# A change to a kernel

A Trainium2 kernel in Tile for eight cores. Each change is traced through the code before it is run; then its result is given, and at the end why.

## The inputs

From the reference program:

~~~python
D_MODEL = 1024
BATCH = 1
SEQ = 512
DEPTH = 2
CHUNK = 64
N_META = 16
SSM_GROUP = 16
SSM_GROUPS = D_MODEL // SSM_GROUP
SSM_STATE = 64
SSM_DT_MIN = 1e-3
SSM_DT_MAX = 1e-1
N_HEADS = 16
N_KV_HEADS = 4
HEAD_DIM = 64
Q_PER_KV = N_HEADS // N_KV_HEADS
WINDOW = 128
WINDOW_CHUNKS = WINDOW // CHUNK
QKV_DIM = (N_HEADS + 2 * N_KV_HEADS) * HEAD_DIM
D_FF = -(-8 * D_MODEL // (3 * 256)) * 256
RMS_EPS = 1e-5
NEG_INF = -1e30
kernel_name = "interleaved_s5_swa_sink_hybrid"
_drawn_inputs = setup_float32
def setup_float32(seed: int = 0) -> dict:
    key = jax.random.key(0)
    ks = jax.random.split(key, 24)
    n_ssm = (DEPTH + 1) // 2
    n_att = DEPTH // 2
    f32 = jnp.float32
    nrm = lambda k, shape, s: jax.random.normal(k, shape, f32) * s
    n_idx = jnp.arange(SSM_STATE, dtype=f32)
    return {
        "x": nrm(ks[0], (BATCH, SEQ, D_MODEL), 1.0),
        "meta_tokens": nrm(ks[1], (N_META, D_MODEL), 1.0),
        "ln_mix": 1.0 + nrm(ks[2], (DEPTH, D_MODEL), 0.02),
        "ln_ffn": 1.0 + nrm(ks[3], (DEPTH, D_MODEL), 0.02),
        "ssm_lam_re": -0.5 + nrm(ks[4], (n_ssm, SSM_GROUPS, SSM_STATE), 0.01),
        "ssm_lam_im": math.pi * n_idx[None, None, :] + nrm(ks[5], (n_ssm, SSM_GROUPS, SSM_STATE), 0.01),
        "ssm_log_dt": jax.random.uniform(ks[6], (n_ssm, SSM_GROUPS), f32,
                                         minval=math.log(SSM_DT_MIN), maxval=math.log(SSM_DT_MAX)),
        "ssm_b_re": nrm(ks[7], (n_ssm, SSM_GROUPS, SSM_STATE, SSM_GROUP), (2 * SSM_GROUP) ** -0.5),
        "ssm_b_im": nrm(ks[8], (n_ssm, SSM_GROUPS, SSM_STATE, SSM_GROUP), (2 * SSM_GROUP) ** -0.5),
        "ssm_c_re": nrm(ks[9], (n_ssm, SSM_GROUPS, SSM_GROUP, SSM_STATE), SSM_STATE ** -0.5),
        "ssm_c_im": nrm(ks[10], (n_ssm, SSM_GROUPS, SSM_GROUP, SSM_STATE), SSM_STATE ** -0.5),
        "ssm_d": nrm(ks[11], (n_ssm, D_MODEL), 1.0),
        "ssm_w_glu_a": nrm(ks[12], (n_ssm, D_MODEL, D_MODEL), D_MODEL ** -0.5),
        "ssm_w_glu_b": nrm(ks[13], (n_ssm, D_MODEL, D_MODEL), D_MODEL ** -0.5),
        "attn_w_qkv": nrm(ks[14], (n_att, D_MODEL, QKV_DIM), D_MODEL ** -0.5),
        "attn_b_qkv": nrm(ks[15], (n_att, QKV_DIM), 0.02),
        "attn_sinks": nrm(ks[16], (n_att, N_HEADS), 0.5),
        "attn_w_o": nrm(ks[17], (n_att, N_HEADS * HEAD_DIM, D_MODEL), (N_HEADS * HEAD_DIM) ** -0.5),
        "attn_b_o": nrm(ks[18], (n_att, D_MODEL), 0.02),
        "ffn_w_gate": nrm(ks[19], (DEPTH, D_MODEL, D_FF), D_MODEL ** -0.5),
        "ffn_w_up": nrm(ks[20], (DEPTH, D_MODEL, D_FF), D_MODEL ** -0.5),
        "ffn_w_down": nrm(ks[21], (DEPTH, D_FF, D_MODEL), D_FF ** -0.5),
        "ln_f": 1.0 + nrm(ks[22], (D_MODEL,), 0.02),
    }
def setup_float32(seed=0):
    import zlib
    import numpy as np
    out = dict(_drawn_inputs(seed))
    spreads = {}
    factors = {'ln_mix': 5.061,
     'ln_ffn': 2.93,
     'ssm_lam_re': 64.0,
     'attn_b_qkv': 2.863,
     'attn_sinks': 64.0,
     'attn_b_o': 19.821,
     'ln_f': 7.964}
    for name, (base, spread) in spreads.items():
        noise = np.random.default_rng([zlib.crc32(name.encode()), seed]).standard_normal(out[name].shape)
        drawn = base * np.exp(spread * noise) if base else spread * noise
        out[name] = __import__('jax').numpy.asarray(drawn.astype(out[name].dtype))
    for name, factor in factors.items():
        out[name] = (out[name] * factor).astype(out[name].dtype)
    return out
def setup_inputs():
    return {k: jnp.asarray(v).astype(jnp.bfloat16) for k, v in setup_float32(0).items()}
~~~

## The kernel

This version passes the check below. Parts that the changes do not touch are left out, as marked.

~~~python
import math
import concourse.bass as bass
from concourse import mybir
ALL = ("core_a", "core_b", "hbm")
G8 = [list(range(8))]
BF = mybir.dt.bfloat16
F32 = mybir.dt.float32
HF = mybir.dt.float16
AF = mybir.ActivationFunctionType
OP = mybir.AluOpType
AX = mybir.AxisListType
D = 1024
T = 8
NCH = 66
TOK = ((0, 144), (144, 128), (272, 128), (400, 128))
DF = 352
EPS = 1e-5
MAGIC = 12582912.0
NS = 3
class Bank:
    def __init__(self, shape, dt, name):
        self.shape, self.dt, self.name, self.t = shape, dt, name, None
    def __call__(self):
        return self.t
class Op:
    pass
class Sched:
    LAT = 0.13
    ENGS = ("IN", "PE", "ACT", "DVE", "POOL", "SP")
    def __init__(self, psp):
        self.psp, self.ops, self.writer, self.readers, self.m = psp, [], {}, {}, 0
# ... lines 32 to 124 left out
    def emit(self):
# ... lines 126 to 136 left out
        Sched.last = order
        done, loads = [], []
        print("planned", end, how)
        for op in order:
            for b in op.banks:
                if b.t is None:
                    b.t = self.psp.tile(b.shape, b.dt, name=b.name, tag=f"bank{bank[b]}")
            op.ins = op.fn()
            if op.eng == "SP":
                gate = [d for d in done if d.end <= op.start]
                if gate:
                    self.hold(op.ins, max(gate, key=lambda d: d.end).ins)
                if len(loads) >= 3:
                    self.hold(op.ins, loads[-3])
                loads.append(op.ins)
            elif op.eng in ("PE", "ACT", "DVE") and op.ins is not None:
                done.append(op)
def input_shard_spec():
    return {
        "x": (None, None, ALL),
        "meta_tokens": (None, ALL),
# ... lines 158 to 175 left out
    }
def bc(ap, axis, n):
    ap = ap.unsqueeze(axis)
    shape = list(ap.shape)
    shape[axis] = n
    return ap.to_broadcast(shape)
def kernel(tc, ins, outs):
    nc = tc.nc
    from contextlib import ExitStack
    with ExitStack() as st:
        sb = st.enter_context(tc.sbuf_pool(name="sb", bufs=1))
        ps = st.enter_context(tc.psum_pool(name="ps", bufs=1))
        build(tc, nc, ins, outs[0], sb, ps)
def build(tc, nc, ins, out, sb, psp):
    pe, ve, ac, po, sy = nc.tensor, nc.vector, nc.scalar, nc.gpsimd, nc.sync
    def S(shape, dt, name):
        return sb.tile(shape, dt, name=name)
    def X(shape, dt, name, tag):
        return sb.tile(shape, dt, name=name, tag=tag)
    def tt(eng, o, a, b, op):
        return eng.tensor_tensor(out=o, in0=a, in1=b, op=op)
    def ts(eng, o, a, s1, s2, op0, op1=OP.bypass):
        return eng.tensor_scalar(out=o, in0=a, scalar1=s1, scalar2=s2, op0=op0, op1=op1)
    def stt(o, a, s, b, op0, op1):
        return ve.scalar_tensor_tensor(out=o, in0=a, scalar=s, in1=b, op0=op0, op1=op1)
    def act(o, i, f, **k):
        return ac.activation(out=o, in_=i, func=f, **k)
    def mm(o, l, r, start, stop):
        return pe.matmul(o, l, r, start=start, stop=stop)
    xs = S([NCH, T, 128], BF, "xs")
    lam = S([8, 2, 2, 64], BF, "lam")
# ... lines 207 to 211 left out
    AGP = "R p f -> S p R f"
    sy.dma_start(out=lam[:, 0], in_=bc(ins["ssm_lam_re"][0], 1, 2))
    sy.dma_start(out=lam[:, 1], in_=bc(ins["ssm_lam_im"][0], 1, 2))
    sy.dma_start(out=xs[2:NCH], in_=ins["x"][0].rearrange("(c t) d -> c t d", t=T))
    ac.dma_start(out=ldt[:], in_=ins["ssm_log_dt"][0].partition_broadcast(128))
    ac.dma_start(out=xs[0:2], in_=ins["meta_tokens"].rearrange("(c t) d -> c t d", t=T))
    for i, nm in enumerate(("ssm_b_re", "ssm_b_im")):
        sy.dma_start(out=braw[64 * i:64 * i + 64], in_=ins[nm][0].rearrange("g n p -> n g p"))
# ... lines 220 to 230 left out
    lnf = S([32, D], BF, "lnf")
    col = lambda ap: ap.unsqueeze(1)
    pid = sy.partition_id()
    kvo = (pid // 2) * 64
    wide = S([128, 240], BF, "wide")
    po.memset(wide[:], 1.0)
    po.affine_select(out=wide[:], in_=wide[:], pattern=[[-1, 240]], compare_op=OP.is_equal,
                     fill=0.0, base=0, channel_multiplier=1)
    ident = wide[:, 0:128]
    kt = S([128, 16], F32, "kt")
    po.iota(kt[:, 0:8], pattern=[[-1, 8]], base=7, channel_multiplier=0, allow_small_or_imprecise_dtypes=True)
    po.iota(kt[:, 8:16], pattern=[[1, 8]], base=1, channel_multiplier=0, allow_small_or_imprecise_dtypes=True)
    for l in range(2):
        ve.memset(wgu[l][:, :, :, DF:384], 0.0)
        ve.memset(wdn[l][96:128, 2], 0.0)
    halfpi = S([128, 1], F32, "halfpi")
    ve.memset(halfpi[:], math.pi / 2)
    epst = S([128, 1], F32, "epst")
    ve.memset(epst[:], EPS)
    nsgn = S([128, 1], F32, "nsgn")
    ve.memset(nsgn[0:64], 1.0)
    ve.memset(nsgn[64:128], -1.0)
    onec = S([128, 1], BF, "onec")
    ve.memset(onec[:], 1.0 / D)
    one8 = S([8, 128], BF, "one8")
    ve.memset(one8[:], 1.0)
    blk = S([128, 128], BF, "blk")
    po.memset(blk[:], 1.0 / D)
    po.affine_select(out=blk[:], in_=blk[:], pattern=[[-16, 8], [0, 16]], compare_op=OP.is_ge,
                     fill=0.0, base=0, channel_multiplier=1)
    po.affine_select(out=blk[:], in_=blk[:], pattern=[[16, 8], [0, 16]], compare_op=OP.is_ge,
                     fill=0.0, base=15, channel_multiplier=-1)
    JT = S([128, 128], BF, "JT")
    po.memset(JT[:], 0.0)
    ve.tensor_copy(JT[64:128, 0:64], ident[64:128, 64:128])
    ve.tensor_copy(JT[0:64, 64:128], ident[0:64, 0:64])
    ve.tensor_scalar(out=JT[64:128, 0:64], in0=JT[64:128, 0:64], scalar1=-1.0, scalar2=None, op0=OP.mult, op1=OP.bypass)
    id16 = S([128, 128], HF, "id16")
    ve.tensor_copy(id16[:], ident)
    kr = S([128, NCH], F32, "kr")
    po.iota(kr[:], pattern=[[8, NCH]], base=-8, channel_multiplier=0, allow_small_or_imprecise_dtypes=True)
    skm = S([128, 16], F32, "skm")
    ve.tensor_copy(skm[:], ident[:, 112:128])
    colf = S([128, 8], F32, "colf")
    def hold(dma, ins):
        tc.add_manual_dep(dma.ins, ins.ins.name, mybir.DependencyInfo(mybir.DependencyClass.Sync, mybir.DependencyReason.DATA),
                          reason="paces the loads between the exchanges")
    o = Sched(psp)
    o.hold = hold
    cnt = [0]
    def Bk(shape, dt, name):
        cnt[0] += 1
        return Bank(shape, dt, f"{name}_{cnt[0]}")
    cPE = lambda n: 0.00052 * n + 0.005
    cA = lambda n: 0.09 + 0.00085 * n
    cD = lambda n: 0.07 + 0.00105 * n
    cD2 = lambda n: 0.07 + 0.00053 * n
    cP = lambda n: 0.1 + 0.0018 * n
    cX = lambda n: 0.0057 * n + 0.05
    def mms(out, pairs, ncol, outs, ins):
        def go():
            ps_, o_ = pairs(), out()
            for i, (l, r) in enumerate(ps_):
                last = mm(o_, l, r, i == 0, i == len(ps_) - 1)
            return last
        o("PE", ncol, outs, ins, go)
    def table(name, cost=1.28):
        o("ACT", cost, ["tab"], [], lambda: ac.preload_act_table_set(name))
    for k_, t_ in (("lam", 3.0), ("ldt", 2.8), ("xs", 4.2), ("braw", 5.0), ("rows", 6.5), ("craw", 6.0)):
        o("IN", t_, [k_], [], lambda: None)
    after = []
    def load(key, dma, dst, src, cost=0.5):
        o("SP", cost, [key], list(after), lambda: sy.dma_start(out=dst, in_=src), dma=dma)
    def load_rows(key, dst, src, dma, step=4):
        for k0 in range(0, 8, step):
            load((key, k0), dma * step / 8, dst[:, k0:k0 + step, 0:src.shape[2]], src[:, k0:k0 + step])
    kp = lambda ap: ap.rearrange("(k p) f -> p k f", p=128)
    keys8 = lambda key: [(key, 0), (key, 4)]
    wqkv = kp(ins["attn_w_qkv"][0])
    bqkv = ins["attn_b_qkv"][0].unsqueeze(1)
    def load_cols():
        for i, nm, l in ((0, "ln_ffn", 0), (1, "ln_mix", 1), (2, "ln_ffn", 1)):
            load(("cols", i), 0.06, cols[:, i:i + 1], col(ins[nm][l]))
        load(("cols", 3), 0.06, cols[:, 3:4], bqkv[bass.ds(pid * 128, 128)])
        for j in range(2):
            h = slice(64 * j, 64 * j + 64)
            load(("cols", 4, j), 0.06, cols[h, 4:5], bqkv[bass.ds(kvo + 1024 + 256 * j, 64)])
            load(("cols", 7, j), 0.06, cols[h, 7:8], ins["attn_sinks"][0:1, j:j + 1].to_broadcast([64, 1]))
        load(("cols", 6), 0.06, cols[:, 6:7], col(ins["attn_b_o"][0]))
    colkeys = [("cols", i) for i in (0, 1, 2, 3, 6)] + [("cols", i, j) for i in (4, 7) for j in range(2)]
    def load_gu(l):
        for i, nm in enumerate(("ffn_w_gate", "ffn_w_up")):
            load_rows(("wgu", l, i), wgu[l][:, i], kp(ins[nm][l]), 2.17)
    def load_dn(l):
        for i in range(2):
            load(("wdn", l, i), 0.8, wdn[l][:, i], ins["ffn_w_down"][l, 128 * i:128 * i + 128])
        load(("wdn", l, 2), 0.6, wdn[l][0:96, 2], ins["ffn_w_down"][l, 256:352])
    def loads1():
        after[:] = ["ss0"]
        for i, nm in enumerate(("ssm_w_glu_a", "ssm_w_glu_b")):
            load_rows(("wglu", i), wglu[:, i], kp(ins[nm][0]), 1.46)
        load_cols()
        load_gu(0)
        load_dn(0)
    def loads2():
        after[:] = [("X1", NM - 1)]
        load_rows("wq", wq[:], wqkv[:, :, bass.ds(pid * 128, 128)], 1.46)
        for j in range(2):
            load_rows(("wkv", j), wkv[:, :, j], wqkv[:, :, bass.ds(kvo + 1024 + 256 * j, 64)], 0.73)
        load_rows("wo", wo[:], kp(ins["attn_w_o"][0]), 1.46)
        load_gu(1)
        load_dn(1)
        load("lnf", 0.2, lnf[:], ins["ln_f"][:].partition_broadcast(32))
    NM = len(TOK)
    NT = [n for _, n in TOK]
    M0 = [16 if t == 0 else 0 for t, _ in TOK]
    NR = [n - z for n, z in zip(NT, M0)]
    CH = ((0, 34), (34, 32))
    NC = len(CH)
    part_of = [0 if t < 272 else 1 for t, _ in TOK]
    TRIG = "silu_and_others"
    LNEXP = "natural_log_exp_and_others"
    GELU = "gelu_apprx_tanh_and_others"
# ... lines 354 to 366 left out
    def ltr():
        for i in range(2):
            pe.transpose(plam()[:, i], lam[:, i], wide[0:8, 0:8])
# ... lines 370 to 372 left out
    o("DVE", 0.08, ["lim"], [plam], lambda: ve.tensor_copy(lim[:], plam()[:, 1]))
# ... lines 374 to 388 left out
    o("DVE", 0.4, [("xg", 1)], ["xs"], lambda: ve.tensor_copy(xg[:, 4:8], xv[:, 4:8]))
    def xtr(h):
        for g in range(4 * h, 4 * h + 4):
            pe.transpose(xT()[:, g], xg[:, g].rearrange("c t p -> c (t p)"), wide[0:NCH, 0:NCH])
# ... lines 393 to 401 left out
    def ssx():
        with tc.collective(replica_groups=G8, shared_outs=[ss0g[:]], sems=1, stream="s0_0") as cc:
            inc = cc.remote_dma_broadcast_einops(ss0g[:], ss0[:], remote_sem=cc.sems[0], repeat=AGP)
            cc.wait_inc(cc.sems[0], inc, acquire=[ss0g[:]])
# ... lines 406 to 409 left out
    def qs():
        tt(ve, den[:], lre[:], lre[:], OP.mult)
        tt(ve, t0[:], lim[:], lim[:], OP.mult)
        tt(ve, den[:], den[:], t0[:], OP.add)
        ve.reciprocal(den[:], den[:])
        tt(ve, qre[:], lre[:], den[:], OP.mult)
        tt(ve, qim[:], lim[:], den[:], OP.mult)
# ... lines 417 to 421 left out
    def cfun():
        nim = Lim[:, :, 8]
        ts(ve, nre[:], Lre[:, :, 8], -1.0, None, OP.add)
        tt(ve, t1[:], nim, qim[:], OP.mult)
        tt(ve, t2[:], nim, qre[:], OP.mult)
        tt(ve, cre[:], nre[:], qre[:], OP.mult)
        tt(ve, cim[:], nre[:], qim[:], OP.mult)
        tt(ve, cre[:], cre[:], t1[:], OP.add)
        tt(ve, cim[:], t2[:], cim[:], OP.subtract)
# ... lines 431 to 433 left out
    def ffun():
        cr, ci = bc(cre[:], 2, 8), bc(cim[:], 2, 8)
        lr, li = Lre[:, :, 0:8], Lim[:, :, 0:8]
        tt(ve, Fre[:], lr, cr, OP.mult)
        tt(ve, f3[:], li, ci, OP.mult)
        tt(ve, Fim[:], lr, ci, OP.mult)
        tt(ve, f4[:], li, cr, OP.mult)
        tt(ve, Fre[:], Fre[:], f3[:], OP.subtract)
        tt(ve, Fim[:], Fim[:], f4[:], OP.add)
    o("DVE", 1.0, ["F"], ["c"], ffun)
    gain = rows[:, 0].rearrange("p (g c) -> p g c", g=8)
    BA = S([128, 8, 16], F32, "BA")
    BB = S([128, 8, 16], F32, "BB")
# ... lines 447 to 451 left out
    CA = S([128, 8, 16], F32, "CA")
    CB = S([128, 8, 16], F32, "CB")
    C16 = S([128, 8, 16], HF, "C16")
    def ctr():
        for i in range(2):
            pe.transpose(pc()[:, i], craw[:, 2 * i:2 * i + 2].rearrange("p a n -> p (a n)"), ident)
# ... lines 458 to 462 left out
    def dgf():
        tt(po, dgk[:], rows[:, 0].rearrange("p (g c) -> p g c", g=8), rows[:, 1].rearrange("p (g c) -> p g c", g=8), OP.mult)
        tt(po, dgk[:], dgk[:], bc(skm[:], 1, 8), OP.mult)
# ... lines 466 to 478 left out
        def wtr(pw=pw, hf=hf):
            for i in range(4):
                g = hf * 4 + i
                mm(pw()[:, i], W1[:, g].rearrange("n t p -> n (t p)"), ident, True, False)
                mm(pw()[:, i], W2[:, g].rearrange("n t p -> n (t p)"), ident, False, True)
        o("PE", 0.6, [pw], [("W1", hf), ("W2", hf)], wtr)
        o("ACT", cA(512), [("Wst", hf)], [pw], lambda pw=pw, gs=gs: ac.copy(Wst[:, gs], pw()[:]))
        o("DVE", cD(256), [("Wsw", hf, 0)], [pw], lambda pw=pw, gs=gs: ve.tensor_copy(Wsw[:, gs, 0:64], pw()[:, :, 64:128]))
        o("ACT", cA(256), [("Wsw", hf, 1)], [pw],
          lambda pw=pw, gs=gs: ac.mul(out=Wsw[:, gs, 64:128], in_=pw()[:, :, 0:64], mul=-1.0))
        def kfun(hf=hf):
            for i in range(4):
                g = hf * 4 + i
                mm(pg()[:, g], W1[:, g].rearrange("n t p -> n (t p)"), C16[:, g], True, False)
                mm(pg()[:, g], W2[:, g].rearrange("n t p -> n (t p)"), C16[:, g], False, True)
# ... lines 494 to 496 left out
    M = S([128, 8, T, 16], HF, "M")
    for hf in range(2):
        pm = Bk([128, 4, 8, 16], F32, "pm")
        def mfun(hf=hf, pm=pm):
            for i in range(4):
                t = hf * 4 + i
                mm(pm()[:, i], wide[:, 16 * (7 - t):16 * (7 - t) + 128], K16[:], True, True)
# ... lines 504 to 506 left out
            o("DVE", cD(512), [("M", hf)], [pm], lambda pm=pm, tsl=tsl: ve.tensor_copy(M[:, :, tsl], pm()[:].rearrange("p t g c -> p g t c")))
# ... lines 508 to 526 left out
    WD = [n + 1 if m < NC - 1 else n for m, (_, n) in enumerate(CH)]
# ... lines 528 to 537 left out
    o("DVE", 0.6, ["rs0"], ["ss0g"],
      lambda: ve.tensor_reduce(out=rs0[:], in_=ss0g[:].rearrange("p r c -> p c r"), axis=AX.X, op=OP.add))
    o("ACT", 0.15, ["rs0"], ["rs0", "tab"], lambda: act(rs0[:], rs0[:], AF.Ln, bias=epst[:]))
    o("ACT", 0.15, ["rs0"], ["rs0", "tab"], lambda: act(rs0[:], rs0[:], AF.Exp, scale=-0.5))
    for m in range(NC):
        sl = slice(CH[m][0], CH[m][0] + CH[m][1])
# ... lines 544 to 548 left out
    def ssm(m):
        o.m = m * NM // NC
        c0, n = CH[m]
        wd = WD[m]
# ... lines 553 to 556 left out
        def pin(p, w):
            for g in range(8):
                mm(p()[:, g], w[:, g], u[:, g, c0:c0 + wd - 1], True, True)
        o("PE", 0.3, [p1], wk_ + [("u", m)], lambda: pin(p1, Wst))
        o("PE", 0.3, [p2], wk2_ + [("u", m)], lambda: pin(p2, Wsw))
        cst, snt = cs[:, :, c0:c0 + wd], sn[:, :, c0:c0 + wd]
        b = X([128, 8, wd], F32, f"b{m}", f"X2{m}" if m else "X40")
        b2 = X([128, 8, wd - 1], F32, f"b2{m}", f"X3{m}")
        s = S([128, 8, wd], F32, f"s{m}")
        w = 8 * (wd - 1)
        o("DVE", cD(w), [("b", m)], [p1, "cs"], lambda: tt(ve, b[:, :, 1:wd], p1()[:], cst[:, :, 1:wd], OP.mult))
        o("DVE", cD(w), [("b2", m)], [p2, "sn"], lambda: tt(ve, b2[:], p2()[:], snt[:, :, 1:wd], OP.mult))
        o("DVE", cD(w), [("b", m)], [("b", m), ("b2", m)], lambda: tt(ve, b[:, :, 1:wd], b[:, :, 1:wd], b2[:], OP.add))
        if m == 0:
            o("DVE", 0.08, [("b0", m)], [], lambda: ve.memset(b[:, :, 0:1], 0.0))
        else:
            pc_, sp = carry[0], carry[1]
            o("DVE", 0.08, [("b0", m)], [("s", m - 1)], lambda: ve.tensor_copy(b[:, :, 0:1], sp[:, :, pc_:pc_ + 1]))
        fl = lambda t_: t_[:].rearrange("p g c -> p (g c)")
        o("DVE", 0.1 + 0.0021 * 8 * wd, [("s", m)], [("b", m), ("b0", m), ("rate", m)],
          lambda: ve.tensor_tensor_scan(out=fl(s), data0=fl(rate[m]), data1=fl(b), initial=0.0, op0=OP.mult, op1=OP.add))
        if len(carry) < 2:
            carry.append(None)
# ... lines 580 to 585 left out
        psv = Bk([128, 8, n], F32, "psv")
        mms(lambda: psv()[:], lambda: [(ident, q1[:]), (JT[:], q2[:])], 2 * cPE(8 * n), [psv], [("q1", m), ("q2", m)])
        o("ACT", cA(8 * n), [("sv", m)], [psv], lambda: ac.copy(sv[:], psv()[:]))
        gl = S([n, T, 8, 16], HF, f"gl{m}")
        for k in range(2):
            py = Bk([n, 4, T, 16], F32, "py")
            def yfun(py=py, k=k):
                for i in range(4):
                    g = k * 4 + i
                    mm(py()[:, i], u[:, g, c0:c0 + n], M[:, g], True, False)
                    mm(py()[:, i], sv[:, g], E1[:, g], False, False)
                    mm(py()[:, i], sv[:, g], E2[:, g], False, True)
            o("PE", 1.1, [py], [("u", m), ("M", 0), ("M", 1), ("sv", m), "E1", ("E2", k)], yfun)
            o("ACT", cA(512), [("gl", m, k)], [py, "tab"],
              lambda py=py, k=k: act(gl[:, :, k * 4:k * 4 + 4].rearrange("p t g c -> p g t c"), py()[:], AF.Gelu_apprx_tanh))
        pt = Bk([128, T, n], HF, "pt")
        def gtr():
            for t in range(T):
                pe.transpose(pt()[:, t], gl[:, t], id16[0:n, 0:n])
        o("PE", 0.5, [pt], [("gl", m, 0), ("gl", m, 1)], gtr)
        gsend[m] = S([128, n, T], HF, f"gs{m}")
        o("DVE", cD(8 * n), [("gs", m)], [pt], lambda: ve.tensor_copy(gsend[m][:], pt()[:].rearrange("p t c -> p c t")))
    h0 = S([128, NCH, T], BF, "h0")
    def resid0():
        o.m = 0
        hT = Bk([128, T, NCH], BF, "hT")
        def htr():
            for t in range(T):
                pe.transpose(hT()[:, t], xs[:, t], wide[0:NCH, 0:NCH])
        o("PE", 0.5, [hT], ["xs"], htr)
        o("ACT", cA(528), ["h0"], [hT], lambda: ac.copy(h0[:], hT()[:].rearrange("p t c -> p c t")))
    nsend = [0] * NM
    def exchange(m, dst, src, pat, how, outs, ins, n):
        def go():
            nsend[m] += 1
            with tc.collective(replica_groups=G8, shared_outs=[dst()], sems=1, stream=f"s{m}_{nsend[m] % NS}") as cc:
                inc = cc.remote_dma_broadcast_einops(dst(), src(), remote_sem=cc.sems[0], **{how: pat})
                cc.wait_inc(cc.sems[0], inc, acquire=[dst()])
        o("POOL", 0.15, outs, ins, go, dma=cX(n))
    def TB(shape, dt, name, tag=None):
        t = X(shape, dt, name, tag) if tag else S(shape, dt, name)
        return t
    kT = S([128, 528], HF, "kT")
    vT = S([128, 528], HF, "vT")
    vm = S([16, 64], HF, "vm")
    sink = colf[:, 7:8]
    qb = []
    for m in range(NM):
        qb.append(S([128, NR[m] // 64, 128], HF, f"qb{m}"))
        po.memset(qb[m][:], 0.0)
    selp = S([128, 48], HF, "selp")
    po.memset(selp[:], 0.0)
    self32 = S([128, 16], F32, "self32")
    ve.tensor_reduce(out=self32[:], in_=ident.rearrange("k (r p) -> k p r", r=8), axis=AX.X, op=OP.add)
    ve.tensor_copy(selp[:, 16:32], self32[:])
    vpid = ve.partition_id()
    gt_ = [S([128, 3, NT[m]], F32, f"gt{m}") for m in range(NM)]
    th_ = [S([128, 3, NT[m]], F32, f"th{m}") for m in range(NM)]
    G = lambda m: (gt_[m], ("gt", m))
    TH = lambda m: (th_[m], ("th", m))
    h1, h2, h3, hg, sg, R_, a_ = ([None] * NM for _ in range(7))
    def sigmoid(e, ek, x, xk, n):
        o("ACT", cA(n), [ek], [xk, "tab"], lambda: act(e, x, AF.Exp, scale=-1.0))
        o("ACT", cA(n), [ek], [ek], lambda: act(e, e, AF.Ln, bias=1.0))
        o("ACT", cA(n), [ek], [ek], lambda: act(e, e, AF.Exp, scale=-1.0))
    gg_ = [None] * NC
    def send_g(m):
        n = 8 * CH[m][1]
        gg_[m] = gg = S([128, 8, n], HF, f"gg{m}")
        exchange(o.m, lambda: gg[:], lambda: gsend[m][:].rearrange("p c t -> p (c t)"), AGP, "repeat", [("GG", m)], [("gs", m)], n)
    def glu(m):
        o.m = m
        t0_, n = TOK[m]
        gg = gg_[part_of[m]]
        kg = ("GG", part_of[m])
        g0 = t0_ - TOK[part_of.index(part_of[m])][0]
        pa = Bk([128, n], F32, "pa")
        pb = Bk([128, n], F32, "pb")
        for i, p in ((1, pb), (0, pa)):
            mms(lambda p=p: p()[:], lambda i=i: [(wglu[:, i, k], gg[:, k, g0:g0 + n]) for k in range(8)], 8 * cPE(n), [p], [kg] + keys8(("wglu", i)))
        th, tk = TH(m)
        gt, gk = G(m)
        th, gt = th[:, 0], gt[:, 0]
        o("DVE", cD(n), [tk], [pb], lambda: ts(ve, th[:], pb()[:], -40.0, None, OP.max))
        sigmoid(th[:], tk, th[:], tk, n)
        o("DVE", cD(n), [gk], [pa, tk], lambda: tt(ve, gt[:], pa()[:], th[:], OP.mult))
        h1[m] = X([128, n], F32, f"h1{m}", f"h13{m}")
        o("DVE", cD(n), [("h1", m)], [gk, "h0"],
          lambda: tt(ve, h1[m][:], gt[:], h0[:, t0_ // 8:(t0_ + n) // 8].rearrange("p c t -> p (c t)"), OP.add))
    def send_h(m, res, rk, lncol, key, n):
        o.m = m
        ck = "a" if key == "c" else key
        hs = X([128, n], HF, f"hs{key}{m}", f"hs{ck}{m}")
        s2 = X([128, n], BF, f"s2{key}{m}", f"s2{ck}{m}")
        ss = S([1, n], BF, f"ss{key}{m}")
        xt = dict(a=1, b=3, c=1)[key]
        hg[m] = g = TB([128, 8, n], HF, f"hg{key}{m}", f"X{xt}{m}")
        sg[m] = q = S([8, n], BF, f"sg{key}{m}")
        o("DVE", cD2(n), [("hs", key, m)], [rk, "colf"], lambda: ts(ve, hs[:], res[:], colf[:, lncol:lncol + 1], None, OP.mult))
        exchange(m, lambda: g[:], lambda: hs[:], AGP, "repeat", [(f"X{xt}", m)], [("hs", key, m)], n)
        o("ACT", cA(n), [("s2", key, m)], [rk], lambda: act(s2[:], res[:], AF.Square))
        pr = Bk([1, n], F32, "pr")
        mms(lambda: pr()[:], lambda: [(onec[:], s2[:])], cPE(n), [pr], [("s2", key, m)])
        o("ACT", cA(n), [("ss", key, m)], [pr], lambda: ac.copy(ss[:], pr()[:]))
        exchange(m, lambda: q[:], lambda: ss[:], "R p f -> S (R p) f", "repeat", [("sg", m)], [("ss", key, m)], 1)
        prs = Bk([128, n], F32, "prs")
        R = X([128, n], F32, f"R{key}{m}", f"R{ck}{m}")
        R_[m] = (R, ("R", key, m))
        kR = R_[m][1]
        mms(lambda: prs()[:], lambda: [(one8[:], q[:])], cPE(n), [prs], [("sg", m)])
        o("ACT", cA(n), [kR], [prs], lambda: act(R[:], prs()[:], AF.Ln, bias=epst[:]))
        o("ACT", cA(n), [kR], [kR], lambda: act(R[:], R[:], AF.Exp, scale=-0.5))
        return (f"X{xt}", m)
    def up(m, l, hk, n):
        o.m = m
        a = a_[m] = TB([128, 3, n], HF, f"act{l}{m}", f"act{m}")
        g = hg[m]
        R, kR = R_[m]
        pg_ = Bk([128, 3, n], F32, "pgate")
        pu_ = Bk([128, 3, n], F32, "pup")
        for i, p in ((0, pg_), (1, pu_)):
            for f in range(3):
                mms(lambda p=p, f=f: p()[:, f],
                    lambda i=i, f=f: [(wgu[l][:, i, k, f * 128:f * 128 + 128], g[:, k]) for k in range(8)],
                    8 * cPE(n), [(p, f)], [hk] + keys8(("wgu", l, i)))
        gt, gk = G(m)
        th, tk = TH(m)
        gv, tv = gt[:, :, 0:n], th[:, :, 0:n]
        gf, uf = [(pg_, f) for f in range(3)], [(pu_, f) for f in range(3)]
        o("DVE", cD(3 * n), [gk], gf + [kR], lambda: tt(ve, gv, pg_()[:], bc(R[:], 1, 3), OP.mult))
        o("DVE", cD2(3 * n), [gk], [gk], lambda: ts(ve, gv, gv, -40.0, None, OP.max))
        sigmoid(tv, tk, gv, gk, 3 * n)
        o("DVE", cD(3 * n), [gk], [gk, tk], lambda: tt(ve, gv, gv, tv, OP.mult))
        o("DVE", cD(3 * n), [("act", m)], [gk] + uf, lambda: tt(ve, a[:], gv, pu_()[:], OP.mult))
    def down0(m):
        o.m = m
        n = NT[m]
        a = a_[m]
        part = TB([128, 8, n], HF, f"part{m}", f"X2{m}")
        rcv = TB([128, 8, n], HF, f"rcv{m}", f"X4{m}")
        ka = [("act", m)]
        rg = ((0, 3), (3, 3), (6, 2)) if n > 128 else ((0, 4), (4, 4))
        for i, (r0, nr_) in enumerate(rg):
            pd = Bk([128, nr_, n], F32, "pd")
            for r in range(nr_):
                mms(lambda pd=pd, r=r: pd()[:, r],
                    lambda r=r0 + r: [(wdn[0][:, f, r * 128:r * 128 + 128], a[:, f]) for f in range(3)],
                    3 * cPE(n), [(pd, r)], ka + [("wdn", 0, f) for f in range(3)])
            ks, o_ = [(pd, r) for r in range(nr_)], part[:, r0:r0 + nr_]
            if i == 1:
                o("DVE", cD(nr_ * n), [("X2", m, i)], ks, lambda o_=o_, pd=pd: ve.tensor_copy(o_, pd()[:]))
            else:
                o("ACT", cA(nr_ * n), [("X2", m, i)], ks, lambda o_=o_, pd=pd: ac.copy(o_, pd()[:]))
        exchange(m, lambda: rcv[:], lambda: part[:], "R p S f -> S p R f", "rearrange", [("X4", m)],
                 [("X2", m, i) for i in range(len(rg))], n)
        r4 = TB([128, 4, n], HF, f"r4{m}", f"r4{m}")
        r2 = TB([128, 2, n], F32, f"r2{m}", f"r2{m}")
        R, kR = R_[m]
        h2[m] = S([128, n], F32, f"h2{m}")
        o("DVE", cD2(4 * n), [("r4", m)], [("X4", m)], lambda: tt(ve, r4[:], rcv[:, 0:4], rcv[:, 4:8], OP.add))
        o("DVE", cD2(2 * n), [("r2", m)], [("r4", m)], lambda: tt(ve, r2[:], r4[:, 0:2], r4[:, 2:4], OP.add))
        o("DVE", cD(n), [("r2", m)], [("r2", m)], lambda: tt(ve, r2[:, 0], r2[:, 0], r2[:, 1], OP.add))
        o("DVE", cD(n), [("r2", m)], [("r2", m), kR], lambda: tt(ve, r2[:, 0], r2[:, 0], R[:], OP.mult))
        o("DVE", cD(n), [("h2", m)], [("r2", m), ("h1", m)], lambda: tt(ve, h2[m][:], r2[:, 0], h1[m][:], OP.add))
    idv = id16[64:128, 64:128]
    chunk_m = {}
    for m in range(NM):
        for c in range((TOK[m][0] + M0[m] - 16) // 64, (TOK[m][0] + NT[m] - 16) // 64):
            chunk_m[c] = m
    def qkv(m, hk):
        o.m = m
        t0_, n = TOK[m]
        m0, nr = M0[m], NR[m]
        nc_ = nr // 64
        g = hg[m]
        R, kR = R_[m]
        pk = Bk([128, n], F32, "pk")
        pq = Bk([128, nr], F32, "pq")
        mms(lambda: pk()[:], lambda: [(wkv[:, k].rearrange("p a b -> p (a b)"), g[:, k]) for k in range(8)],
            8 * cPE(n), [pk], [hk] + keys8(("wkv", 0)) + keys8(("wkv", 1)))
        mms(lambda: pq()[:], lambda: [(wq[:, k], g[:, k, m0:n]) for k in range(8)], 8 * cPE(nr), [pq], [hk] + keys8("wq"))
        kv, kk = gt_[m][:, 0], ("gt", m)
        qq, qk = th_[m][:, 0], ("th", m)
        sl = slice(t0_, t0_ + n)
        o("DVE", cD(n), [kk], [pk, kR], lambda: tt(ve, kv[:], pk()[:], R[:], OP.mult))
        o("DVE", cD2(n), [("vT", m)], [kk], lambda: ts(ve, vT[64:128, sl], kv[64:128], colf[64:128, 4:5], None, OP.add))
        o("ACT", cA(n), [("kT", m, 0)], [kk], lambda: act(kT[0:64, sl], kv[0:64], AF.Identity, bias=colf[0:64, 4:5]))
        o("DVE", cD2(n), [("kT", m, 1)], [kk], lambda: ts(ve, kT[64:128, sl], kv[0:64], colf[0:64, 4:5], None, OP.add))
        qv = qq[:, 0:nr]
        o("DVE", cD(nr), [qk], [pq, kR], lambda: tt(ve, qv, pq()[:], R[:, m0:n], OP.mult))
        for j in range(2):
            hs_ = slice(64 * j, 64 * j + 64)
            o_, i_ = qb[m][hs_, :, hs_], qv[hs_].rearrange("p (c q) -> p c q", c=nc_)
            if j:
                o("ACT", cA(nr), [("qb", m, j)], [qk],
                  lambda o_=o_, i_=i_, hs_=hs_: act(o_, i_, AF.Identity, bias=colf[hs_, 3:4]))
            else:
                o("DVE", cD2(nr), [("qb", m, j)], [qk],
                  lambda o_=o_, i_=i_, hs_=hs_: ts(ve, o_, i_, colf[hs_, 3:4], None, OP.add))
    def attn(m):
        o.m = m
# ... lines 787 to 791 left out
        def vt():
            for i, c in enumerate(cs_):
                if c == 0:
                    pe.transpose(pvw()[0:64, 0], vT[64:128, 16:80], idv)
                else:
                    pe.transpose(pvw()[:, i], vT[64:128, 16 + 64 * (c - 1):16 + 64 * (c + 1)], idv)
            if m == 0:
                pe.transpose(pvw()[0:16, 4], vT[64:128, 0:16], idv)
        near = sorted({chunk_m[max(c - 1, 0)] for c in cs_} | {m})
        o("PE", 0.4, [pvw], [("vT", i) for i in near], vt)
        def vcopy():
            if m == 0:
                ve.tensor_copy(vw[0:64, 0], pvw()[0:64, 0])
                ve.tensor_copy(vw[:, 1:nc_], pvw()[:, 1:nc_])
                ve.tensor_copy(vm[:], pvw()[0:16, 4])
            else:
                ve.tensor_copy(vw[:], pvw()[:, 0:nc_])
        o("DVE", 0.6 if m == 0 else 0.35, [("vw", m)] + (["vm"] if m == 0 else []), [pvw], vcopy)
        po_ = Bk([64, nc_, 128], F32, "pout")
        oT = S([128, nc_, 64], HF, f"oT{m}")
        npair = nc_ // 2
        for pr_ in range(npair):
            cc_ = cs_[2 * pr_:2 * pr_ + 2]
            nk = [80 if c == 0 else 144 for c in cc_]
            sc = Bk([128, 2, 144], F32, "sc")
            tg = f"{m}{pr_}"
# ... lines 818 to 824 left out
            def scores(sc=sc, cc_=cc_, pr_=pr_):
                for i, c in enumerate(cc_):
                    lq = qb[m][:, 2 * pr_ + i]
                    if c < 2:
                        w_ = 80 if c == 0 else 144
                        mm(sc()[:, i, 0:w_], lq, kT[:, 0:w_], True, True)
                    else:
                        mm(sc()[:, i, 0:16], lq, kT[:, 0:16], True, True)
                        mm(sc()[:, i, 16:144], lq, kT[:, 16 + 64 * (c - 1):16 + 64 * (c + 1)], True, True)
            near = sorted({chunk_m[max(c - 1, 0)] for c in cc_} | {0})
            o("PE", 0.3, [sc], [("qb", m, 0), ("qb", m, 1)] + [("kT", i, j) for i in near for j in range(2)], scores)
            def rowmax(sc=sc, nk=nk, mx=mx, nm=nm):
                if nk[0] < 144:
                    ve.tensor_reduce(out=mx[:, 0:1], in_=sc()[:, 0, 0:80], axis=AX.X, op=OP.max)
                    ve.tensor_reduce(out=mx[:, 1:2], in_=sc()[:, 1], axis=AX.X, op=OP.max)
                else:
                    ve.tensor_reduce(out=mx[:], in_=sc()[:], axis=AX.X, op=OP.max)
                ts(ve, mx[:], mx[:], 0.125, sink, OP.mult, OP.max)
                ts(ve, nm[:], mx[:], -1.0, None, OP.mult)
            o("DVE", 0.8, [("nm", tg)], [sc], rowmax)
            def expo(sc=sc, nk=nk, nm=nm, p_=p_, l_=l_, es=es):
                for i in range(2):
                    act(p_[:, i, 0:nk[i]], sc()[:, i, 0:nk[i]], AF.Exp, scale=0.125, bias=nm[:, i:i + 1],
                        accum_out=l_[:, i:i + 1])
                act(es[:], nm[:], AF.Exp, bias=sink)
            o("ACT", 1.0, [("p", tg), ("l", tg)], [("nm", tg), sc], expo)
            def norm(p_=p_, l_=l_, es=es, nk=nk):
                tt(ve, l_[:], l_[:], es[:], OP.add)
                ve.reciprocal(l_[:], l_[:])
                for i in range(2):
                    ts(ve, p_[:, i, 0:nk[i]], p_[:, i, 0:nk[i]], l_[:, i:i + 1], None, OP.mult)
            o("DVE", 0.75, [("p", tg)], [("p", tg), ("l", tg)], norm)
            ptw = Bk([128, 4, 128], HF, "ptw")
            def ptrans(p_=p_, ptw=ptw, nk=nk):
                for i in range(2):
                    pe.transpose(ptw()[0:nk[i] - 16, i], p_[:, i, 16:nk[i]], id16[:])
                    pe.transpose(ptw()[0:16, 2 + i], p_[:, i, 0:16], id16[:])
            o("PE", 0.35, [ptw], [("p", tg)], ptrans)
            def pcopy(pT=pT, ptw=ptw, nk=nk):
                if nk[0] < 144:
                    ac.copy(pT[0:64, 0], ptw()[0:64, 0])
                    ac.copy(pT[:, 1], ptw()[:, 1])
                else:
                    ac.copy(pT[:], ptw()[:, 0:2])
            o("ACT", cA(256), [("pT", tg)], [ptw], pcopy)
            o("DVE", cD(256), [("pTm", tg)], [ptw], lambda pTm=pTm, ptw=ptw: ve.tensor_copy(pTm[:], ptw()[0:16, 2:4]))
            def pv(pT=pT, pTm=pTm, nk=nk, pr_=pr_):
                for i in range(2):
                    w_ = nk[i] - 16
                    o_ = po_()[:, 2 * pr_ + i]
                    mm(o_, vw[0:w_, 2 * pr_ + i], pT[0:w_, i], True, False)
                    mm(o_, vm[:], pTm[:, i], False, True)
            o("PE", 0.35, [(po_, pr_)], [("pT", tg), ("pTm", tg), ("vw", m), "vm"], pv)
        pvs = [(po_, i) for i in range(npair)]
        o("DVE", cD(nr), [("oT", m, 0)], pvs, lambda: ve.tensor_copy(oT[0:64], po_()[:, :, 0:64]))
        o("ACT", cA(nr), [("oT", m, 1)], pvs, lambda: ac.copy(oT[64:128], po_()[:, :, 64:128]))
        og = TB([128, 8, nr], HF, f"og{m}", f"X0{m}")
        exchange(m, lambda: og[:], lambda: oT[:].rearrange("p c q -> p (c q)"), AGP, "repeat", [("X0", m)],
                 [("oT", m, 0), ("oT", m, 1)], nr)
        pw_ = Bk([128, nr], F32, "pwo")
        mms(lambda: pw_()[:], lambda: [(wo[:, k], og[:, k]) for k in range(8)], 8 * cPE(nr), [pw_], [("X0", m)] + keys8("wo"))
        h3[m] = X([128, nr], F32, f"h3{m}", f"h13{m}")
        o("DVE", cD(nr), [("h3", m)], [pw_, ("h2", m)],
          lambda: stt(h3[m][:], pw_()[:], colf[:, 6:7], h2[m][:, M0[m]:NT[m]], OP.add, OP.add))
    def tail(m):
        o.m = m
        nr = NR[m]
        nt = nr // 128
        hb = S([128, nr], HF, f"h3b{m}")
        o("ACT", cA(nr), [("hb", m)], [("h3", m)], lambda: ac.copy(hb[:], h3[m][:]))
        pt = Bk([128, nt, 128], HF, "prt")
        def rtr():
            for tl in range(nt):
                pe.transpose(pt()[:, tl], hb[:, tl * 128:tl * 128 + 128], id16[:])
        o("PE", 0.1 * nt, [pt], [("hb", m)], rtr)
        resT = S([128, nt, 128], HF, f"resT{m}")
        o("DVE", cD(nr), [("resT", m)], [pt], lambda: ve.tensor_copy(resT[:], pt()[:]))
        pr = Bk([128, nt], F32, "prk")
        q = sg[m]
        def rsum():
            for tl in range(nt):
                mm(pr()[:, tl:tl + 1], q[:, tl * 128:tl * 128 + 128], one8[:, 0:1], True, True)
        o("PE", 0.1 * nt, [pr], [("sg", m)], rsum)
        rt = S([128, nt], F32, f"rtok{m}")
        o("ACT", 0.1, [("rt", m)], [pr], lambda: act(rt[:], pr()[:], AF.Ln, bias=epst[:]))
        o("ACT", 0.1, [("rt", m)], [("rt", m)], lambda: act(rt[:], rt[:], AF.Exp, scale=-0.5))
        a = a_[m]
        ka = [("act", m)]
        part = TB([128, nt, 8, 128], HF, f"fpart{m}", f"X2{m}")
        for tl in range(nt):
            for ch in range(2):
                pd = Bk([128, 4, 128], F32, "pdn")
                mms(lambda pd=pd: pd()[:],
                    lambda tl=tl, ch=ch: [(a[:, f, tl * 128:tl * 128 + 128], wdn[1][:, f, ch * 512:ch * 512 + 512])
                                          for f in range(3)], 3 * cPE(512), [pd], ka + [("wdn", 1, f) for f in range(3)])
                o_ = part[:, tl, ch * 4:ch * 4 + 4]
                rc = rt[:, tl:tl + 1]
                if ch:
                    o("DVE", cD(512), [("X2", m, tl, ch)], [pd, ("rt", m)],
                      lambda o_=o_, pd=pd, rc=rc: ts(ve, o_, pd()[:], rc, None, OP.mult))
                else:
                    o("ACT", cA(512), [("X2", m, tl, ch)], [pd, ("rt", m)],
                      lambda o_=o_, pd=pd, rc=rc: act(o_, pd()[:], AF.Copy, scale=rc))
        def addres():
            mine = part[:, :, bass.ds(vpid, 1)].rearrange("p t a b -> p t (a b)")
            tt(ve, mine, mine, resT[:], OP.add)
        pk_ = [("X2", m, tl, ch) for tl in range(nt) for ch in range(2)]
        o("DVE", cD2(nr) + 0.1, pk_, pk_ + [("resT", m)], addres)
        rcv = TB([128, nt, 1024], HF, f"frcv{m}", f"X4{m}")
        exchange(m, lambda: rcv[:].rearrange("p a b -> p (a b)"), lambda: part[:].rearrange("p a r b -> p (a r b)"),
                 "R (S p) f -> S (R p) f", "rearrange", [("X4", m)], pk_, nr)
        np_ = 16 * nt
        fs = S([np_, 4], F32, f"fs{m}")
        ob = X([np_, 2, 512], BF, f"ob{m}", f"ob{m % 2}")
        pfs = []
        for ch in range(2):
            pf = Bk([np_, 512], F32, "pf")
            pfs.append(pf)
            junk = X([np_, 512], BF, f"junk{m}{ch}", f"junk{ch}")
            mms(lambda pf=pf: pf()[:], lambda ch=ch: [(selp[:, 16 - 16 * tl:16 - 16 * tl + np_], rcv[:, tl, ch * 512:ch * 512 + 512])
                                                     for tl in range(nt)], nt * cPE(512), [pf], [("X4", m)])
            o("ACT", cA(512), [("fs", m, ch)], [pf],
              lambda ch=ch, pf=pf, junk=junk: act(junk[:], pf()[:], AF.Square, accum_out=fs[:, ch:ch + 1]))
        o("DVE", 0.1, [("fs", m, 2)], [("fs", m, 0), ("fs", m, 1)], lambda: tt(ve, fs[:, 2:3], fs[:, 0:1], fs[:, 1:2], OP.add))
        o("ACT", 0.1, [("fs", m, 3)], [("fs", m, 2)],
          lambda: act(fs[:, 3:4], fs[:, 2:3], AF.Ln, scale=1.0 / D, bias=epst[0:np_]))
        o("ACT", 0.1, [("fs", m, 3)], [("fs", m, 3)], lambda: act(fs[:, 3:4], fs[:, 3:4], AF.Exp, scale=-0.5))
        for ch in range(2):
            o("DVE", cD(512), [("ob", m, ch)], [pfs[ch], ("fs", m, 3), "lnf"],
              lambda ch=ch: stt(ob[:, ch], pfs[ch]()[:], fs[:, 3:4], lnf[0:np_, ch * 512:ch * 512 + 512], OP.mult, OP.mult))
        fo = TB([128, nt, 1024], BF, f"fo{m}", f"X0{m}")
        for tl in range(nt):
            exchange(m, lambda tl=tl: fo[:, tl], lambda tl=tl: ob[16 * tl:16 * tl + 16].rearrange("p a b -> p (a b)"),
                     "R p f -> S (R p) f", "repeat", [("X0", m, tl)], [("ob", m, 0), ("ob", m, 1), ("X0", m)], nr // nt)
        def store():
            for tl in range(nt):
                t0_ = TOK[m][0] + M0[m] - 16 + 128 * tl
                (sy, ac)[tl].dma_start(out=out[0, t0_:t0_ + 128], in_=fo[:, tl])
        o("POOL", 0.01, [("out", m)], [("X0", m, tl) for tl in range(nt)], store)
    def colcopy():
        ve.tensor_copy(colf[:, 0:5], cols[:, 0:5])
        ve.tensor_copy(colf[:, 6:8], cols[:, 6:8])
    o("DVE", 0.2, ["colf"], colkeys, colcopy)
    resid0()
    for m in range(NC):
        ssm(m)
        send_g(m)
    table(LNEXP)
    hk = [None] * NM
    for m in range(NM):
        glu(m)
        hk[m] = send_h(m, h1[m], ("h1", m), 0, "a", NT[m])
    loads2()
    for m in range(NM):
        up(m, 0, hk[m], NT[m])
        down0(m)
        hk[m] = send_h(m, h2[m], ("h2", m), 1, "b", NT[m])
    for m in range(NM):
        qkv(m, hk[m])
        attn(m)
        hk[m] = send_h(m, h3[m], ("h3", m), 2, "c", NR[m])
    for m in range(NM):
        up(m, 1, hk[m], NR[m])
        tail(m)
    ET = mybir.EngineType
    with tc.manual_schedule(engines={ET.PE, ET.Activation, ET.DVE, ET.SP}):
        o.emit()
~~~

## The check

Each version is built for the chip and then run in the instruction-level simulator with its race detector on. The run must end, and the outputs must be finite and agree with the reference within bounds. A version can fail by a data race, a semaphore race, a deadlock, NaN or inf, wrong values, a read of memory that it has not written, or a refusal by the build. The simulator fills memory that was never written with NaN and refuses most reads of bytes that still belong to an earlier tile. Tile gives a tile its slot at its first write; tiles of one tag take their slots in the order in which the code first writes them, while other ready work may be reordered; a deadlock over slots is found when the kernel is built.

## Change 1, to the kernel above

~~~diff
--- before.py
+++ after.py
@@ -252,8 +252,8 @@
     ve.memset(nsgn[64:128], -1.0)
     onec = S([128, 1], BF, "onec")
     ve.memset(onec[:], 1.0 / D)
-    one8 = S([8, 128], BF, "one8")
-    ve.memset(one8[:], 1.0)
+    ones = S([128, 128], HF, "ones")
+    ve.memset(ones[:], 1.0)
     blk = S([128, 128], BF, "blk")
     po.memset(blk[:], 1.0 / D)
     po.affine_select(out=blk[:], in_=blk[:], pattern=[[-16, 8], [0, 16]], compare_op=OP.is_ge,
@@ -643,7 +643,7 @@
     th_ = [S([128, 3, NT[m]], F32, f"th{m}") for m in range(NM)]
     G = lambda m: (gt_[m], ("gt", m))
     TH = lambda m: (th_[m], ("th", m))
-    h1, h2, h3, hg, sg, R_, a_ = ([None] * NM for _ in range(7))
+    h1, h2, h3, hg, rtok, R_, a_ = ([None] * NM for _ in range(7))
     def sigmoid(e, ek, x, xk, n):
         o("ACT", cA(n), [ek], [xk, "tab"], lambda: act(e, x, AF.Exp, scale=-1.0))
         o("ACT", cA(n), [ek], [ek], lambda: act(e, e, AF.Ln, bias=1.0))
@@ -672,34 +672,51 @@
         h1[m] = X([128, n], F32, f"h1{m}", f"h13{m}")
         o("DVE", cD(n), [("h1", m)], [gk, "h0"],
           lambda: tt(ve, h1[m][:], gt[:], h0[:, t0_ // 8:(t0_ + n) // 8].rearrange("p c t -> p (c t)"), OP.add))
+    KT = lambda n: 1 if n == 128 else 2
     def send_h(m, res, rk, lncol, key, n):
         o.m = m
         ck = "a" if key == "c" else key
-        hs = X([128, n], HF, f"hs{key}{m}", f"hs{ck}{m}")
+        k = KT(n)
+        hs = X([128, NT[m] + 2 * KT(NT[m])], HF, f"hs{key}{m}", f"hs{ck}{m}")
         s2 = X([128, n], BF, f"s2{key}{m}", f"s2{ck}{m}")
-        ss = S([1, n], BF, f"ss{key}{m}")
         xt = dict(a=1, b=3, c=1)[key]
-        hg[m] = g = TB([128, 8, n], HF, f"hg{key}{m}", f"X{xt}{m}")
-        sg[m] = q = S([8, n], BF, f"sg{key}{m}")
-        o("DVE", cD2(n), [("hs", key, m)], [rk, "colf"], lambda: ts(ve, hs[:], res[:], colf[:, lncol:lncol + 1], None, OP.mult))
-        exchange(m, lambda: g[:], lambda: hs[:], AGP, "repeat", [(f"X{xt}", m)], [("hs", key, m)], n)
+        w = n + 2 * k
+        g = TB([128, 8, w], HF, f"hg{key}{m}", f"X{xt}{m}")
+        hg[m] = g
         o("ACT", cA(n), [("s2", key, m)], [rk], lambda: act(s2[:], res[:], AF.Square))
-        pr = Bk([1, n], F32, "pr")
-        mms(lambda: pr()[:], lambda: [(onec[:], s2[:])], cPE(n), [pr], [("s2", key, m)])
-        o("ACT", cA(n), [("ss", key, m)], [pr], lambda: ac.copy(ss[:], pr()[:]))
-        exchange(m, lambda: q[:], lambda: ss[:], "R p f -> S (R p) f", "repeat", [("sg", m)], [("ss", key, m)], 1)
+        o("DVE", cD2(n), [("hs", key, m, 0)], [rk, "colf"],
+          lambda: ts(ve, hs[:, 0:n], res[:], colf[:, lncol:lncol + 1], None, OP.mult))
+        pr = Bk([128, k], F32, "pr")
+        def sums():
+            for i in range(k):
+                last = mm(pr()[:, i:i + 1], s2[:, 16 * i:16 * i + 128], onec[:], True, True)
+            return last
+        o("PE", 0.08 * k, [pr], [("s2", key, m)], sums)
+        o("DVE", 0.09, [("hs", key, m, 1)], [pr], lambda: ve.tensor_copy(hs[:, n:w].bitcast(F32), pr()[:]))
+        exchange(m, lambda: g[:], lambda: hs[:, 0:w], AGP, "repeat", [(f"X{xt}", m)], [("hs", key, m, i) for i in range(2)], n)
+        rt = S([128, k], F32, f"rt{key}{m}")
+        dg = S([128, n], HF, f"dg{key}{m}")
+        R = X([128, n], F32, f"R{key}{m}", f"R{ck}{m}")
+        kt_, kR = ("rt", key, m), ("R", key, m)
+        R_[m] = (R, kR)
+        rtok[m] = (rt, kt_)
+        o("DVE", 0.12, [kt_], [(f"X{xt}", m)],
+          lambda: ve.tensor_reduce(out=rt[:], in_=g[:, :, n:w].bitcast(F32).rearrange("p r k -> p k r"), axis=AX.X, op=OP.add))
+        o("ACT", 0.12, [kt_], [kt_], lambda: act(rt[:], rt[:], AF.Ln, bias=epst[:]))
+        o("ACT", 0.12, [kt_], [kt_], lambda: act(rt[:], rt[:], AF.Exp, scale=-0.5))
+        def diag():
+            if k == 2:
+                ts(ve, dg[:, 0:16], id16[:, 0:16], rt[:, 0:1], None, OP.mult)
+            return ts(ve, dg[:, n - 128:n], id16[:], rt[:, k - 1:k], None, OP.mult)
+        o("DVE", 0.12 * k, [("dg", key, m)], [kt_], diag)
         prs = Bk([128, n], F32, "prs")
-        R = X([128, n], F32, f"R{key}{m}", f"R{ck}{m}")
-        R_[m] = (R, ("R", key, m))
-        kR = R_[m][1]
-        mms(lambda: prs()[:], lambda: [(one8[:], q[:])], cPE(n), [prs], [("sg", m)])
-        o("ACT", cA(n), [kR], [prs], lambda: act(R[:], prs()[:], AF.Ln, bias=epst[:]))
-        o("ACT", cA(n), [kR], [kR], lambda: act(R[:], R[:], AF.Exp, scale=-0.5))
+        mms(lambda: prs()[:], lambda: [(ones[:], dg[:])], cPE(n), [prs], [("dg", key, m)])
+        o("ACT", cA(n), [kR], [prs], lambda: ac.copy(R[:], prs()[:]))
         return (f"X{xt}", m)
     def up(m, l, hk, n):
         o.m = m
         a = a_[m] = TB([128, 3, n], HF, f"act{l}{m}", f"act{m}")
-        g = hg[m]
+        g = hg[m][:, :, 0:n]
         R, kR = R_[m]
         pg_ = Bk([128, 3, n], F32, "pgate")
         pu_ = Bk([128, 3, n], F32, "pup")
@@ -757,7 +774,7 @@
         t0_, n = TOK[m]
         m0, nr = M0[m], NR[m]
         nc_ = nr // 64
-        g = hg[m]
+        g = hg[m][:, :, 0:n]
         R, kR = R_[m]
         pk = Bk([128, n], F32, "pk")
         pq = Bk([128, nr], F32, "pq")
@@ -899,15 +916,7 @@
         o("PE", 0.1 * nt, [pt], [("hb", m)], rtr)
         resT = S([128, nt, 128], HF, f"resT{m}")
         o("DVE", cD(nr), [("resT", m)], [pt], lambda: ve.tensor_copy(resT[:], pt()[:]))
-        pr = Bk([128, nt], F32, "prk")
-        q = sg[m]
-        def rsum():
-            for tl in range(nt):
-                mm(pr()[:, tl:tl + 1], q[:, tl * 128:tl * 128 + 128], one8[:, 0:1], True, True)
-        o("PE", 0.1 * nt, [pr], [("sg", m)], rsum)
-        rt = S([128, nt], F32, f"rtok{m}")
-        o("ACT", 0.1, [("rt", m)], [pr], lambda: act(rt[:], pr()[:], AF.Ln, bias=epst[:]))
-        o("ACT", 0.1, [("rt", m)], [("rt", m)], lambda: act(rt[:], rt[:], AF.Exp, scale=-0.5))
+        rt, kt_ = rtok[m]
         a = a_[m]
         ka = [("act", m)]
         part = TB([128, nt, 8, 128], HF, f"fpart{m}", f"X2{m}")
@@ -920,10 +929,10 @@
                 o_ = part[:, tl, ch * 4:ch * 4 + 4]
                 rc = rt[:, tl:tl + 1]
                 if ch:
-                    o("DVE", cD(512), [("X2", m, tl, ch)], [pd, ("rt", m)],
+                    o("DVE", cD(512), [("X2", m, tl, ch)], [pd, kt_],
                       lambda o_=o_, pd=pd, rc=rc: ts(ve, o_, pd()[:], rc, None, OP.mult))
                 else:
-                    o("ACT", cA(512), [("X2", m, tl, ch)], [pd, ("rt", m)],
+                    o("ACT", cA(512), [("X2", m, tl, ch)], [pd, kt_],
                       lambda o_=o_, pd=pd, rc=rc: act(o_, pd()[:], AF.Copy, scale=rc))
         def addres():
             mine = part[:, :, bass.ds(vpid, 1)].rearrange("p t a b -> p t (a b)")
~~~

### Trace

1. Hunks in order.
- `one8` [8,128] BF becomes `ones` [128,128] HF, filled by `ve.memset`.
- The list `sg` becomes `rtok`.
- `send_h`: `hs` is now `NT[m] + 2 * KT(NT[m])` columns wide. The `ss` and `sg{key}` tiles and their exchange go. `hg` becomes [128,8,w]. `pr` becomes [128,k]. New tiles are `rt` and `dg`, and R now comes from a matmul over `dg`.
- `up` and `qkv` slice `hg[m][:, :, 0:n]`.
- `tail` drops `pr`, `rsum` and its own `rt`, and takes `rtok[m]`.
- The two `pdn` evacuations depend on `kt_` in place of `("rt", m)`.

2. Shapes. TOK gives n = 144, 128, 128, 128, and NR is 128 everywhere. For keys a and b with m=0, k=2 and w=148; for m=1..3, k=1 and w=130. For key c, n=128, k=1, w=130 for every m. The `hs` tile is 148 or 130 wide and is sliced `hs[:, 0:w]`, so c with m=0 uses 130 of 148 columns. No index leaves a tile.

3. Does the sums matmul give the right tokens? `mm(pr()[:, i:i + 1], s2[:, 16 * i:16 * i + 128], onec[:], True, True)` has K=128 channels, M=128 tokens and N=1. With k=2, i=0 covers tokens 0..127 and i=1 covers 16..143, ending exactly at 144. With k=1 it covers 0..127. Both operands are bf16 and the output is fp32 PSUM. The second start=True clears the bank's written bits but not data (the Trainium skill's "PSUM — Partial Sum Buffer"). Column 0 was a complete one-matmul group, so its value stays.

4. Is the packed write legal? `ve.tensor_copy(hs[:, n:w].bitcast(F32), pr()[:])`: 2k halves become k words. The byte offset is 288 or 256, both multiples of 4 from the tile start. It is PSUM fp32 into SBUF on VectorE, which may read PSUM. Columns 0:n come from the `ts` and n:w from this copy, so all w columns are written. The exchange lists `("hs", key, m, i) for i in range(2)`, so both are awaited in the plan, and Tile tracks the tile accesses themselves.

5. Does the exchange put partials where they are read? Pattern "R p f -> S p R f" puts rank R's `hs[p, f]` at `g[p, R, f]`. Partition p holds token p's partial over that rank's 128 channels; with k=2, column 1 holds token 16+p's. The reader takes `g[:, :, n:w].bitcast(F32).rearrange("p r k -> p k r")`. The row step is 148 or 130 halves, i.e. 74 or 65 words, and the start n is even, so every word is aligned. Reducing over r sums eight ranks. `onec` holds 1/1024, so the result is the mean square over 1024 channels, as before; Ln with `epst` and Exp with -0.5 follow in fp32.

6. Could fp32 bits carried as fp16 become NaN? The low half of a partial may look like an fp16 NaN. The exchange has one dtype on both sides and does no arithmetic, and the only arithmetic reader goes through the F32 view. `up` and `qkv` stop at 0:n. The printed lines show no fp16 arithmetic on those columns; the builder's treatment of a bitcast on a strided slice, and any finite test on a copy, remain unprinted.

7. Does the diagonal return R? For m=0: `dg[:, 0:16]` = id16[:, 0:16]·rt[:,0], so column t holds rt of token t. `dg[:, 16:144]` = id16·rt[:,1], so column 16+j holds entry j, token 16+j. For n=128, `n - 128` is 0 and k-1 is 0. All columns are written. `ones[:]` transposed times `dg` sums one nonzero per column and spreads it over 128 partitions. K=M=128, N≤144, both fp16, 576 bytes of one bank. Rounding 1/rms to fp16 has 11 significant bits; the old path rounded each rank's sum to bf16, so accuracy does not worsen. Off-diagonal terms are finite times zero.

8. `tail`: which `rt` is in `rtok[m]`? The last call of `send_h` per m is key "c", with k=1. nt = 1, so `rt[:, 0:1]` is indexed by token partition, matching the matmul output whose rows are tokens of `a`. Key `("rt","c",m)` is the one returned in `kt_`. No printed reader of `sg` or `one8` remains. Left-out lines of build, ssm and attn could name them; they are not guessed at.

9. Streams. Removing one exchange per `send_h` shifts `nsend`. For m=0 the streams are now: ssx 0, g 1, a 2, down 0, b 1, og 2, c 0, frcv 1, fo 2. For m=1: a 1, down 2, b 0, og 1, c 2, frcv 0, fo 1. m=2 starts with g on 1, and m=3 follows m=1. Can a peer's increment of exchange e+3 reach a core still waiting on e? Core A sends e+3 only after receiving e+2 from B, since each send uses the previous receive: a needs GG, down needs X1 and R, b needs X4, og needs X3 through kT and qb, c needs X0, frcv needs `rt` and `act`, fo needs X4. B sent e+2 after receiving e+1, itself reached from e, so B's wait on e has passed. The removed wait on `sg` is replaced by the wait on X1 or X3, which carries the same sums.

10. Slot reuse. X1{m} passes from `hga` to `hgc`. Its readers are `up` and now the reduce. The reduce feeds R, which `up` and `down0` need, hence precedes h2, b, og and c locally. A remote c write from A follows B's og, so B's reduce of a is done. The `hs`, `s2` and `R` tags pass a to c along the same chain: the `s2a` reader `sums` precedes the a exchange, and `Ra`'s last reader produces h2. Could slots form a circle? Every edge runs from a towards c, with none back. `rt` and `dg` have names of their own per key and m.

11. Neighbours and tables. The in-place Ln/Exp on `rt` depend on the received exchange, which depends on h1 through `sigmoid` with "tab", so they run after `table(LNEXP)`. `ac.copy` is in every set per the Trainium skill's "ScalarE: Activation LUTs". The pointer scalar `rt` is fp32 with fp16 input, legal on VectorE, and both inputs start at partition 0.

12. Space. Twelve `ss` and twelve `sg` rows of at least 256 bytes go (over 6 KiB). Twelve `dg` rows (about 3.1 KiB), small `rt` tiles and 8·4k bytes per `hg` slot arrive. The net is smaller. `pr` needs k columns of one bank, less than before.

13. Weighing. No fault was found. The riskiest new access is the strided read `g[:, :, n:w].bitcast(F32)`, closed by even n and w and by `[(f"X{xt}", m)]`, which makes it follow the exchange. What remains is an unprinted builder rule on bitcasts or fp16-viewed bytes, or a hidden use of a removed name. The forecast is that the version passes.

Verdict before the run: it passes the check (chance of passing: 80 in 100).

### Result

The version produced NaN or inf.

~~~text
concourse.bass_interp.WorkerFailure: Worker process crashed during simulation: 1 (exit code 1), 2 (exit code 1), 3 (exit code 1), 4 (exit code 1), 5 (exit code 1), 6 (exit code 1), 7 (exit code 1), 8 (exit code 1)
Worker 1 raised bass_rust.NonfiniteError: hsa0_266 has 6 nan elements, 0.0316722972972973%
(The other workers' errors are in this exception's `raised`, and on stderr.)
~~~

## Trying a fix

All eight workers stop with an error; the text shows worker 1's: `hsa0_266` has 6 NaN elements, 0.03167%. That share gives 6 of 18944 = 128·148 elements, the fp16 tile `hs` of key a, m=0, with `w = 144 + 2·2`. `ve.tensor_copy(hs[:, n:w].bitcast(F32), pr()[:])` puts 256 fp32 words there. About one low half in 32 has all five fp16 exponent bits set, so roughly eight NaNs are expected, and six fits. Step 6 saw these patterns but let them through because nothing computes on them; the fp16 exchange source is what is tested. A repair can send finite fp16 values. Every key and m uses this pack. An fp16 head plus an fp16 remainder keeps the precision, one exchange and all widths; the reader must then add both pieces.

~~~diff
--- before.py
+++ after.py
@@ -693,7 +693,10 @@
             return last
         o("PE", 0.08 * k, [pr], [("s2", key, m)], sums)
-        o("DVE", 0.09, [("hs", key, m, 1)], [pr], lambda: ve.tensor_copy(hs[:, n:w].bitcast(F32), pr()[:]))
+        def pack():
+            ve.tensor_copy(hs[:, n:n + k], pr()[:])
+            return tt(ve, hs[:, n + k:w], pr()[:], hs[:, n:n + k], OP.subtract)
+        o("DVE", 0.18, [("hs", key, m, 1)], [pr], pack)
         exchange(m, lambda: g[:], lambda: hs[:, 0:w], AGP, "repeat", [(f"X{xt}", m)], [("hs", key, m, i) for i in range(2)], n)
-        rt = S([128, k], F32, f"rt{key}{m}")
+        rt = S([128, 2 * k], F32, f"rt{key}{m}")
         dg = S([128, n], HF, f"dg{key}{m}")
         R = X([128, n], F32, f"R{key}{m}", f"R{ck}{m}")
@@ -701,8 +704,10 @@
         R_[m] = (R, kR)
         rtok[m] = (rt, kt_)
-        o("DVE", 0.12, [kt_], [(f"X{xt}", m)],
-          lambda: ve.tensor_reduce(out=rt[:], in_=g[:, :, n:w].bitcast(F32).rearrange("p r k -> p k r"), axis=AX.X, op=OP.add))
-        o("ACT", 0.12, [kt_], [kt_], lambda: act(rt[:], rt[:], AF.Ln, bias=epst[:]))
-        o("ACT", 0.12, [kt_], [kt_], lambda: act(rt[:], rt[:], AF.Exp, scale=-0.5))
+        def total():
+            ve.tensor_reduce(out=rt[:], in_=g[:, :, n:w].rearrange("p r j -> p j r"), axis=AX.X, op=OP.add)
+            return tt(ve, rt[:, 0:k], rt[:, 0:k], rt[:, k:2 * k], OP.add)
+        o("DVE", 0.2, [kt_], [(f"X{xt}", m)], total)
+        o("ACT", 0.12, [kt_], [kt_], lambda: act(rt[:, 0:k], rt[:, 0:k], AF.Ln, bias=epst[:]))
+        o("ACT", 0.12, [kt_], [kt_], lambda: act(rt[:, 0:k], rt[:, 0:k], AF.Exp, scale=-0.5))
         def diag():
             if k == 2:
~~~

Columns n to n+k hold rounded partials and the next k hold remainders, both finite while partials stay within fp16 range; all w columns are written and no bitcast is left. `rt` grows by at most 8 bytes a row in each of twelve tiles. `diag` and `tail` still read the first k columns. The remaining risks are a partial above 65504, columns 130 to 147 of `hsc0` if a test spans whole tiles, and a race or slot fault hidden until now. They weigh moderately. Chance of passing: 77 in 100.

The patched version passed the check.

The run confirms that finite fp16 pieces clear the NaN; nothing was run on a chip. The patch cures the fault and keeps the single exchange. "keeps the precision" is not exact: two fp16 pieces carry about 22 significant bits against 24 of fp32, fewer where the remainder is subnormal. It gives up one-copy packing for a subtract and an add. "the fp16 exchange source is what is tested" is likely, but the message names no access.

## Why change 1 failed

The rule that decides the case is read from the message: its share fits 18944 fp16 elements of `hs`, so the stored halves were judged as fp16, and a bit pattern that no instruction computes on can still fail the check. The tile is declared fp16 and the exchange sends it as fp16, so the run does not tell which of the two dtypes the check goes by. The arithmetic was not at fault, since both ends used the `F32` view and the exchange only copies.

Before the change the sums travelled in `ss` and `sg`, both declared `BF` and filled and read as `BF`, so the stored bits and the declared dtype agreed.

On a chip these bytes would be moved and read back as fp32 unharmed; only the checker objects.

The trace in hindsight. Step 6 asked the right question and conceded that the low half may look like an fp16 NaN. It then closed on there being no fp16 arithmetic, and put "any finite test on a copy" aside as unprinted. That assumed that only arithmetic can expose a NaN, although the check lists NaN or inf as a failure apart from wrong values and does not confine it to arithmetic.

The printed code was enough for a count: `X([128, NT[m] + 2 * KT(NT[m])], HF, ...)` declares fp16, and 256 low halves at about one in 32 make some NaN nearly certain on each core. The trace never made that count. Step 13 named the bitcast read as the riskiest access but closed it by even `n` and `w` and by the order after the exchange; neither bears on bit patterns.

Step 12 leaves out the growth of the `hs` tags, 4k bytes each, which is small and changes nothing. The shapes in steps 2 to 5 and the stream numbers in step 9 recount correctly, and the patched version keeps those of the exchange.

To carry over. When a change packs values through a `bitcast` into a tile of another float dtype, read each stored half in the dtype in which the tile is declared or sent and count how many can be NaN or inf patterns: fp32 low halves in an fp16 tile give about one in 32.
